# A change to a kernel

A Trainium2 kernel in raw Bass. Each change is traced through the code before it is run; then its result is given, and at the end why.

## The inputs

From the reference program:

~~~python
D_MODEL = 1024
BATCH = 1
SEQ = 512
DEPTH = 1
GRID_W = 64
CTX_LEN = 256
HEAD_DIM = 64
ATTN_HEADS = 8
ATTN_KV_HEADS = 2
GQA_GROUP = ATTN_HEADS // ATTN_KV_HEADS
RET_HEADS = 8
ATTN_WIDTH = ATTN_HEADS * HEAD_DIM
KV_WIDTH = ATTN_KV_HEADS * HEAD_DIM
RET_WIDTH = RET_HEADS * HEAD_DIM
MIX_WIDTH = ATTN_WIDTH + RET_WIDTH
IN_PROJ_WIDTH = ATTN_WIDTH + 2 * KV_WIDTH + 4 * RET_WIDTH
SPLITS = (ATTN_WIDTH, ATTN_WIDTH + KV_WIDTH, ATTN_WIDTH + 2 * KV_WIDTH,
          ATTN_WIDTH + 2 * KV_WIDTH + RET_WIDTH, ATTN_WIDTH + 2 * KV_WIDTH + 2 * RET_WIDTH,
          ATTN_WIDTH + 2 * KV_WIDTH + 3 * RET_WIDTH)
FFN_HIDDEN = -(-8 * D_MODEL // (3 * 256)) * 256
N_MOD = 6
QBLOCK = 128
RET_CHUNK = 128
ROPE_BASE = 10000.0
ATTN_SCALE = HEAD_DIM ** -0.5
EPS = 1e-6
N_MIXERS = 2
N_HY_LAYERS = (DEPTH + N_MIXERS - 1) // N_MIXERS
N_ML_LAYERS = DEPTH // N_MIXERS
SHORT_W = 3
HY_EMB_BANDS = 16
HY_EMB_DIM = 1 + 2 * HY_EMB_BANDS
HY_FILTER_WIDTH = 64
ML_HEADS = 4
def setup_inputs(seed=0):
    out = dict(first_inputs(seed))
    for name, value in second_inputs(seed + 1).items():
        if name != "x":
            out[name + "_2"] = value
    return out
def setup_inputs(seed=0):
    import zlib
    import numpy as np
    out = dict(_drawn_inputs(seed))
    spreads = {}
    factors = {'g_post_mix': 3.685,
     'g_pre_ffn': 2.929,
     'g_post_ffn': 3.753,
     'q_norm_g': 8.0,
     'k_norm_g': 8.0,
     'mod_b_2': 3.708,
     'norm_g_2': 8.0,
     'final_g_2': 19.845,
     'hy_b_in_2': 8.0,
     'hy_sc_b_2': 8.0,
     'hy_f_b1_2': 8.0,
     'hy_f_b2_2': 8.0,
     'hy_f_b3_2': 7.363,
     'hy_freq_2': 8.0,
     'hy_b_out_2': 200.0,
     'ffn_conv_b_2': 58.98}
    for name, (base, spread) in spreads.items():
        noise = np.random.default_rng([zlib.crc32(name.encode()), seed]).standard_normal(out[name].shape)
        drawn = base * np.exp(spread * noise) if base else spread * noise
        out[name] = jnp.asarray(drawn.astype(out[name].dtype))
    for name, factor in factors.items():
        out[name] = (out[name] * factor).astype(out[name].dtype)
    return out
~~~

## The kernel

This version passes the check below. Parts that the changes do not touch are left out, as marked.

~~~python
from contextlib import ExitStack
import numpy as np
import concourse.bass as bass
from concourse import mybir
F32 = mybir.dt.float32
F32R = mybir.dt.float32r
ALU = mybir.AluOpType
ACT = mybir.ActivationFunctionType
P = 128
D = 1024
KT = D // P
L = 512
# ... lines 13 to 60 left out
PHASES = [("mod_a", 4, U1, False), ("w_in", 22, U1, True), ("mod_b", MOD_B, U1, False),
          ("w_out", 8, U1, True), ("ffn_in", 2 * FT, U1, True), ("ffn_out", 16, U2, True),
          ("hy_in", 24, U1, True), ("hy_out", 8, U1, True), ("up", 2 * FT, U1, True), ("down", 16, U2, True)]
# ... lines 64 to 87 left out
def build(nc, xT, ctxT, cols, mats, w, rope, rdist, crow, mod_x, mod_c, posT, fw, fwout, decay, fwd, inv, out):
    def sb(name, at, shape, dt=F32):
        return nc.alloc_sbuf_tensor_at(name, shape, dt, offset=BASE + at)
    with ExitStack() as stack:
# ... lines 92 to 136 left out
        KR = sb("KR", o_r + 38 * K, [P, NPAIR, LA])
# ... lines 138 to 140 left out
        VT = sb("VT", o_t, [P, 2, LA])
# ... lines 142 to 146 left out
        S = sb("S", o_r, [P, 2, 4, NPAIR, P])
# ... lines 148 to 187 left out
        zN = sb("zN", o_r, [P, 4, 512])
# ... lines 189 to 197 left out
        PS = stack.enter_context(nc.psum_tensor("PS", [P, 8, 512], F32))
# ... lines 199 to 256 left out
        k_h, k_hp, k_col, k_f, k_e, k_k = (sem("k_h"), sem("k_hp"), sem("k_col"), sem("k_f"), sem("k_e"),
                                           sem("k_k"))
        k_w, k_max = sem("k_w"), sem("k_max")
        y_b, y_c, y_z, z_tr, z_n, z_f, z_e, z_b, z_y = (
            sem("y_b"), sem("y_c"), sem("y_z"), sem("z_tr"), sem("z_n"), sem("z_f"), sem("z_e"), sem("z_b"),
            sem("z_y"))
        i_mm, i_ev, i_val, i_hi, i_h = sem("i_mm"), sem("i_ev"), sem("i_val"), sem("i_hi"), sem("i_h")
# ... lines 264 to 343 left out
        def _(sp):
# ... lines 345 to 431 left out
            for i in range(8):
                load_static("hy_out", i)
# ... lines 434 to 439 left out
        def split_hi(act, name, i, r=None):
            o, g, n = ORD[name] + i, START[name] + i, WIDTH[name]
            k = 0 if r is None else r
            act.wait_ge(wload[g % RAW], k * 16 + 16 * (g // RAW + 1))
            if o >= 2:
                act.wait_ge(w_done, k * RAW + (o - 1))
            nc.scalar.activation(wsp[:, o % 2, 0, 0:n], wraw[:, g % RAW, 0:n], ACT.Copy).then_inc(w_hi, 1)
        def split_lo(dve, name, i, r=None):
            o, g, n = ORD[name] + i, START[name] + i, WIDTH[name]
            k = 0 if r is None else r
            dve.wait_ge(w_hi, k * RAW + (o + 1))
            nc.vector.tensor_tensor(wsp[:, o % 2, 1, 0:n], wraw[:, g % RAW, 0:n],
                                    wsp[:, o % 2, 0, 0:n].bitcast(F32), ALU.subtract).then_inc(w_lo, 1)
# ... lines 453 to 464 left out
        def _(pe):
# ... lines 466 to 484 left out
            def filter_tile(j):
                c, t, b = j // 4, j % 4, filter_bank(j)
                par, mt = t // 2, t % 2
# ... lines 488 to 491 left out
                for d in range(2):
# ... lines 493 to 495 left out
                    else:
                        mm = nc.tensor.matmul(PS[:, b + d, :], feat[:, mt * 256 + par:(mt + 1) * 256:2],
# ... lines 498 to 518 left out
            def aux(n):
                if n < NV:
# ... lines 521 to 525 left out
                    for t in range(LA // P):
                        dst = PS[:, 6 + t // 4, (t % 4) * P:(t % 4 + 1) * P]
                        if n == 0:
                            tr = nc.tensor.transpose(dst, VT[:, n % 2, t * P:(t + 1) * P], ident[:, :])
                        else:
                            tr = nc.tensor.matmul(dst, VT[:, n % 2, t * P:(t + 1) * P], centre[:, :], start=True,
                                                  stop=True)
                    tr.then_inc(v_tr, 1)
# ... lines 534 to 547 left out
            def key_transposes(i):
# ... lines 549 to 554 left out
                for t in range(NPAIR):
                    tr = nc.tensor.transpose(PS[:, 2, t * P:(t + 1) * P], KR[:, t, j * P:(j + 1) * P],
                                             ident[:, :])
                tr.then_inc(k_tr, 1)
# ... lines 559 to 746 left out
                        pe.wait_ge(w_lo, i * 4 + (ORD[name] + u + 1))
                        if not first:
                            free, base = (free_a, base_a) if u % 2 == 0 else (free_b, base_b)
                            pe.wait_ge(free, i * 2 + (base + u // 2 - 1))
                        split_matmuls(pe, ORD[name] + u, PS[:, u, :], H, range(KT), 0, True, True,
                                      (n_h, normed) if first and u == 0 else None).then_inc(w_done, 1)
                four(0, True)
                with pe.Fori(1, FT // 2) as i:
                    four(i, False)
            def down(name, base_h, free, base):
                def four(i, first, i_last=False):
                    for u in range(4):
                        pe.wait_ge(w_lo, i * 4 + (ORD[name] + u + 1))
                        if not first and u % 2 == 0:
                            pe.wait_ge(free, i * 2 + (base + u // 2 - 1))
                        if name == "ffn_out" and i_last and u == 3:
                            filter_tile(0)
                            filter_tile(1)
                        k0 = u % 2 * FH
                        split_matmuls(pe, ORD[name] + u, PS[:, u // 2, :], hid, range(k0, k0 + FH), k0, u % 2 == 0,
                                      u % 2 == 1, (h_lo, base_h) if first and u < 2 else None).then_inc(w_done, 1)
                four(0, True)
                with pe.Fori(1, 3) as i:
                    four(i, False)
                four(3, False, True)
            pairs("ffn_in", 2 * KT, h_sl, 0, h_val, 0)
            down("ffn_out", 0, n_y, KT)
            total(4)
            def spectrum_part(a, cos_src, sin_src, c, f, b0):
                src = cos_src if a % 2 == 0 else sin_src
                for mt in range(2):
                    mm = nc.tensor.matmul(PS[:, b0 + a, :], fwdt[:, a, mt, f * P:(f + 1) * P],
                                          src[:, (a // 2) * 2 + mt, c * 512:(c + 1) * 512], start=mt == 0,
                                          stop=mt == 1)
                if cos_src is not sin_src and a == 1 and f == 0:
                    for mt in range(2):
                        mm = nc.tensor.matmul(PS[0:1, b0 + a, :], fwdt[:, a, mt, 0:1],
                                              cos_src[:, mt, c * 512:(c + 1) * 512], start=mt == 0, stop=mt == 1)
                return mm
            def filter_spectrum(k, parts):
                for a in parts:
                    if k:
                        pe.wait_ge(k_e, 4 * (k - 1) + a + 1)
                    spectrum_part(a, HP, HM, k // 2, k % 2, 0).then_inc(k_f, 1)
            filter_tile(2)
            filter_tile(3)
            filter_tile(4)
            pe.wait_ge(s_fwd, 16)
            pe.wait_ge(n_y, 2 * KT)
            pe.wait_ge(k_hp, 4)
            filter_spectrum(0, (0,))
            squares_total(5, range(0, 1))
            filter_spectrum(0, (1,))
            squares_total(5, range(1, 3))
            filter_tile(5)
            filter_spectrum(0, (2,))
            squares_total(5, range(3, 5))
            filter_spectrum(0, (3,))
            squares_total(5, range(5, KT))
            filter_tile(6)
            filter_spectrum(1, range(4))
            filter_tile(7)
            pe.wait_ge(k_hp, 8)
            filter_spectrum(2, range(4))
            filter_spectrum(3, range(4))
            def filter_sums():
                pe.wait_ge(k_sum, 2)
                for j in range(KT):
                    mm = nc.tensor.matmul(PS[:, 7, j:j + 1], absum[:, j * P:(j + 1) * P], ones[:, 0:1],
                                          start=True, stop=True)
                mm.then_inc(k_col, 1)
            def hy_unit(n):
                pe.wait_ge(w_lo, ORD["hy_in"] + n + 1)
                if n == 0:
                    pe.wait_ge(k_e, 14)
                elif n >= 2:
                    pe.wait_ge(y_b, n - 1)
# ... lines 824 to 840 stand in the diff
                        pe.wait_ge(z_n, 4 * (k // 2 + 1))
                        if k:
                            pe.wait_ge(z_b, k)
                        else:
                            pe.wait_ge(k_inv, 1)
                    spectrum_part(a, zN, zN, 0, k % 2, 4).then_inc(z_f, 1)
            for n in range(24):
                hy_unit(n)
                if n == 7:
                    filter_sums()
                elif n == 8:
                    z_transposes(0)
                elif n == 9:
                    z_spectrum(0, (0, 1))
                elif n == 10:
                    z_spectrum(0, (2, 3))
                elif n == 12:
                    z_spectrum(1, (0, 1))
                elif n == 13:
                    z_spectrum(1, (2, 3))
                elif n == 16:
                    z_transposes(1)
                elif n == 17:
                    z_spectrum(2, (0, 1))
                elif n == 18:
                    z_spectrum(2, (2, 3))
                elif n == 20:
                    z_spectrum(3, (0, 1))
                elif n == 21:
                    z_spectrum(3, (2, 3))
            pe.wait_ge(s_inv, 16)
            for j in range(KT):
                if j % 4 == 0:
                    pe.wait_ge(z_y, j // 2 + 2)
                    if j == 0:
                        pe.wait_ge(z_n, 8)
                    else:
                        pe.wait_ge(z_b, 4)
                elif j == 2:
                    pe.wait_ge(y_b, 24)
                for par in range(2):
                    for n in range(4):
                        a, f = 2 * par + n // 2, n % 2
                        mm = nc.tensor.matmul(PS[:, inverse_bank(j), par * 256:(par + 1) * 256],
                                              KS[:, j // 4, f, a, (j % 4) * P:(j % 4 + 1) * P], invt[:, a, f, :],
                                              start=n == 0, stop=n == 3)
                mm.then_inc(i_mm, 1)
            for n in range(8):
                pe.wait_ge(w_lo, ORD["hy_out"] + n + 1)
                if n >= 2:
                    pe.wait_ge(o_ev, n - 1)
                split_matmuls(pe, ORD["hy_out"] + n, PS[:, n % 2, :], H, range(KT), 0, True, True,
                              (i_h, 0) if n == 0 else None).then_inc(w_done, 1)
            total(6)
            pairs("up", 4 * KT, h_cv, 0, h_val, FT)
            down("down", FT, n_x, 3 * KT)
            total(7)
        @block.scalar
        def _(act):
            own = Own(act, s_act)
            SC = nc.scalar
            def root(k):
                SC.preload_act_table_set("natural_log_exp_and_others")
                if k in PE_SUMS:
                    act.wait_ge(n_acc, acc_base(k + 1))
                else:
                    act.wait_ge(n_ss, totals(k))
                if k >= 2:
                    last_tile(act, k - 1)
                SC.activation(rtmp[:, :], PS[:, 6, :], ACT.Ln, bias=col("eps")).then_inc(n_rt, 1)
                act.wait_ge(n_rt, k + 1)
                SC.activation(rstd[:, :], rtmp[:, :], ACT.Exp, scale=-0.5).then_inc(n_rs, 1)
            def square(q, src, n=L):
                if q >= 2:
                    act.wait_ge(n_acc, acc_base(q // KT) + q % KT - 1)
                SC.activation(sqb[:, q % 2, 0:n], src, ACT.Square).then_inc(n_sq, 1)
            def high(k, kt, dst, shift, n=L):
                wait_tile(act, k, kt)
                SC.activation(dst, tb[:, (k * KT + kt) % 4, 0:n], ACT.Identity, bias=shift).then_inc(n_hi, 1)
            def mod_col(chunk, kt, which=0):
                a = DER["mod"] + 2 * (KT * chunk + kt) + which
                return dert[:, a:a + 1]
            def mod2_col(chunk, kt):
                return der("mod2", KT * chunk + kt)
            act.wait_ge(s_cols, 16)
            SC.activation(der("silu_c", 0, 3 * KT), col("c", 0, 3 * KT), ACT.Silu).then_inc(silu_c, 1)
            act.wait_ge(s_crow, 32)
            for v in range(2):
                SC.activation(crow_t[:, v, :], crow_t[:, v, :], ACT.Silu).then_inc(crow_on, 1)
            SC.activation(der("lg_f", 0, 8), col("dec_f", 0, 8), ACT.Exp).then_inc(m_lg, 1)
            SC.activation(der("lg_b", 0, 8), col("dec_b", 0, 8), ACT.Exp).then_inc(m_lg, 1)
            SC.activation(der("lg_p", 0, 8), col("dec_p", 0, 8), ACT.Exp).then_inc(m_lg, 1)
            act.wait_ge(s_x, 32)
            for kt in range(KT):
                square(kt, X[:, kt, :])
            act.wait_ge(s_xc, 16)
            for kt in range(KT):
                square(KT + kt, Xc[:, kt, :], LC)
            SC.preload_act_table_set("natural_log_exp_and_others")
            act.wait_ge(n_acc, KT)
            SC.activation(rtmp[:, :], PS[:, 6, :], ACT.Ln, bias=col("eps")).then_inc(n_rt, 1)
            act.wait_ge(n_acc, 2 * KT)
            SC.activation(accc[:, :], PS[:, 5, 0:LC], ACT.Ln, bias=col("eps")).then_inc(n_rt, 1)
            act.wait_ge(n_rt, 1)
            act.wait_ge(n_rt, 2)
            SC.activation(rstd[:, :], rtmp[:, :], ACT.Exp, scale=-0.5).then_inc(n_rs, 1)
            SC.activation(rstdc[:, :], accc[:, :], ACT.Exp, scale=-0.5).then_inc(n_rs, 1)
            act.wait_ge(m_arg, 1)
            SC.activation(der("kd", 0, 32), der("kd", 0, 32), ACT.Exp).then_inc(r_kd, 1)
            SC.activation(der("gam", 0, 8), der("lg_p", 0, 8), ACT.Exp, scale=float(P)).then_inc(r_kd, 1)
            split_hi(act, "w_in", 0)
            split_hi(act, "w_in", 1)
            for kt in range(KT):
                high(0, kt, H[:, 0, kt, :], mod_col(0, kt))
            for kt in range(KT):
                high(1, kt, Hc[:, 0, kt, :], mod_col(0, kt, 1), LC)
            def filter_sine(l):
                act.wait_ge(f_arg, l + 1)
                SC.activation((fh if l < 2 else feat)[:, :], fa[:, :], ACT.Sin).then_inc(f_sin, 1)
            def root_of_head(m):
                if not normed_head(m):
                    return
                act.wait_ge(q_ss, 1 if m == NV else m - NQA + 2)
                if m == NV:
                    own(SC.activation(RT[:, L:LA], PS[:, 6, 0:LC], ACT.Ln, bias=col("eps")))
                else:
                    act.wait_ge(q_done, rope_count(m))
                own(SC.activation(RT[:, 0:L], PS[:, 5, :], ACT.Ln, bias=col("eps")))
                w_ = LA if m == NV else L
                SC.activation(RT[:, 0:w_], RT[:, 0:w_], ACT.Exp, scale=-0.5).then_inc(q_rt, 1)
            for n in range(22):
                act.wait_ge(w_done, ORD["w_in"] + n + 1)
                if n + 2 < 22:
                    split_hi(act, "w_in", n + 2)
# ... lines 975 to 978 left out
                if n < NV:
                    if n >= 2:
                        act.wait_ge(v_tr, n - 1)
                    own(SC.activation(VT[:, n % 2, 0:L], lat, ACT.Copy))
                    SC.activation(VT[:, n % 2, L:LA], ctx, ACT.Copy).then_inc(q_ev, 1)
# ... lines 984 to 990 left out
                if normed_head(n):
                    g = col("k_g") if n == NV else col("q_g")
                    own(SC.activation(SQ[:, 0:L], lat, ACT.Square))
                    if n == NV:
                        own(SC.activation(SQ[:, L:LA], ctx, ACT.Square))
                        own(SC.activation(RU[:, n % 2, L:LA], ctx, ACT.Copy, scale=g))
                    SC.activation(RU[:, n % 2, 0:L], lat, ACT.Copy, scale=g).then_inc(q_ev, 1)
                elif n < NG:
                    own(SC.activation(KR[:, n - 6, L:LA], ctx, ACT.Copy, scale=HD**-0.5))
                    SC.activation(RU[:, n % 2, 0:L], lat, ACT.Copy, scale=HD**-0.5).then_inc(q_ev, 1)
                elif n < NQA:
                    SC.activation(G[:, n - NG, :], lat, ACT.Silu).then_inc(q_ev, 1)
                else:
                    SC.activation(RU[:, n % 2, 0:L], lat, ACT.Copy).then_inc(q_ev, 1)
# ... lines 1005 to 1015 left out
                elif n in (18, 19):
# ... lines 1017 to 1019 left out
                    SC.activation(Kst[own_rows, e, :], KA[own_rows, :], ACT.Copy).then_inc(a_kh, 1)
                elif n == 20:
                    for e in range(2):
                        own_rows, _ = head_rows(e)
                        SC.activation(K2[own_rows, e, :], KA[own_rows, :], ACT.Copy).then_inc(a_kh, 1)
            def query_high(t):
# ... lines 1026 to 1031 left out
                for e in range(2):
                    own_rows, _ = head_rows(e)
                    SC.activation(q_high(t, e)[own_rows, :], QA[own_rows, t, :], ACT.Copy).then_inc(a_qh, 1)
            def ret_out(t):
# ... lines 1036 to 1039 left out
                SC.activation(QR[:, t, :], out_bank(t), ACT.Copy).then_inc(r_o, 1)
# ... lines 1041 to 1046 left out
            def gn_high(t):
                act.wait_ge(g_val, t + 1)
                SC.activation(H[:, 0, 4 + t, :], G[:, t, :], ACT.Copy).then_inc(g_hi, 1)
            def shift_high(h):
# ... lines 1051 to 1053 left out
                SC.activation(q_low(t, e)[other, :], PS[other, 4, :], ACT.Copy).then_inc(a_mh, 1)
# ... lines 1055 to 1068 left out
            def att_high(t):
                act.wait_ge(a_o, 2 * (t + 1))
                SC.activation(H[:, 0, t, :], R[:, t % 2, :], ACT.Copy).then_inc(a_h, 1)
# ... lines 1072 to 1089 left out
            for h in range(8):
# ... lines 1091 to 1104 left out
                if h == 7:
                    split_hi(act, "w_out", 0)
# ... lines 1107 to 1112 left out
                else:
                    split_hi(act, "w_out", 1)
            inverse_sum(7)
            att_high(3)
            for n in range(8):
                act.wait_ge(w_done, ORD["w_out"] + n + 1)
                if n + 2 < 8:
                    split_hi(act, "w_out", n + 2)
                square(2 * KT + n, PS[:, n % 2, :])
                SC.activation(Ym[:, n, :], PS[:, n % 2, :], ACT.Copy).then_inc(n_y, 1)
            split_hi(act, "ffn_in", 0)
# ... lines 1124 to 1128 left out
            split_hi(act, "ffn_in", 1)
            for kt in range(KT):
                high(3, kt, H[:, 0, kt, :], mod_col(3, kt))
            act.wait_ge(s_crow, 48)
            SC.activation(crow_t[:, 1, :], crow_t[:, 1, :], ACT.Silu).then_inc(crow_on, 1)
            def ffn_four(i, first, last):
                for u in range(4):
                    act.wait_ge(w_done, i * 4 + (ORD["ffn_in"] + u + 1))
                    if not (last and u >= 2):
                        split_hi(act, "ffn_in", u + 2, i)
                    else:
                        split_hi(act, "ffn_out", u - 2)
                    j = u // 2
                    if u % 2 == 0:
                        if not first or u == 2:
                            act.wait_ge(h_val, i * 2 + j)
                        SC.activation(sl[:, j, :], PS[:, u, :], ACT.Silu).then_inc(h_sl, 1)
                    else:
                        act.wait_ge(h_val, i * 2 + (j + 1))
                        SC.activation(hid[:, 0, i * 2 + j, :], hv[:, j, :], ACT.Copy).then_inc(h_hi, 1)
            ffn_four(0, True, False)
            with act.Fori(1, FT // 2 - 1) as i:
                ffn_four(i, False, False)
            ffn_four(FT // 2 - 1, False, True)
            def down_four(i, last):
                for u in range(4):
                    act.wait_ge(w_done, i * 4 + (ORD["ffn_out"] + u + 1))
                    if not (last and u >= 2):
                        split_hi(act, "ffn_out", u + 2, i)
                    j = u // 2
                    if u % 2:
                        act.wait_ge(n_acc, i * 2 + (acc_base(4) + j - 1))
                        SC.activation(sqb[:, j, :], PS[:, j, :], ACT.Square).then_inc(n_sq, 1)
                        SC.activation(Y[:, i * 2 + j, :], PS[:, j, :], ACT.Copy).then_inc(n_y, 1)
            act.wait_ge(h_lo, FT)
            with act.Fori(0, 3) as i:
                down_four(i, False)
            down_four(3, True)
            split_hi(act, "hy_in", 0)
            act.wait_ge(m_rd, MOD_B + MOD_C)
            root(4)
            def squares(kts):
                for kt in kts:
                    act.wait_ge(n_x, KT + kt + 1)
                    square(5 * KT + kt, X[:, kt, :])
            def spectrum_out(k, parts=range(4)):
                if k >= 2:
                    act.wait_ge(k_k, k - 1)
                for a in parts:
                    act.wait_ge(k_f, 4 * k + a + 1)
                    SC.activation(kE[:, k % 2, a, :], PS[:, a, :], ACT.Copy).then_inc(k_e, 1)
            def highs(kts):
                for kt in kts:
                    high(5, kt, H[:, 0, kt, :], mod2_col(0, kt))
            def absolute(c):
                cs = slice(c * 512, (c + 1) * 512)
                SC.activation(HP[:, :, cs], HP[:, :, cs], ACT.Abs)
                SC.activation(HM[:, :, cs], HM[:, :, cs], ACT.Abs).then_inc(k_abs, 1)
            squares(range(0, 3))
            squares(range(3, 5))
            spectrum_out(0, (0, 1))
            squares(range(5, 7))
            spectrum_out(0, (2,))
            squares(range(7, KT))
            spectrum_out(0, (3,))
            root(5)
            split_hi(act, "hy_in", 1)
            highs(range(0, 2))
            highs(range(2, 4))
            spectrum_out(1, (0, 1))
            highs(range(4, 6))
            spectrum_out(1, (2, 3))
            highs(range(6, KT))
            spectrum_out(2)
            spectrum_out(3)
            absolute(0)
            act.wait_ge(y_c, 1)
            def hy_unit(n):
# ... lines 1207 to 1212 stand in the diff
                if 2 <= n < 18:
                    act.wait_ge(y_z, n // 2)
                SC.activation(ca[:, n % 2, :], PS[:, n % 2, :], ACT.Identity, bias=der("mx", n),
                              scale=col("hy_sc_w", 3 * n + 1)).then_inc(y_b, 1)
            def z_tokens(c):
                if c:
# ... lines 1219 to 1225 stand in the diff
                for a in range(2):
                    act.wait_ge(z_f, 4 * k + a + 1)
                    SC.activation(zE[:, a, :], PS[:, 4 + a, :], ACT.Copy).then_inc(z_e, 1)
            for n in range(24):
                hy_unit(n)
                if n == 1:
                    absolute(1)
                elif n == 8:
                    act.wait_ge(k_max, 2)
                    act.wait_ge(k_k, 4)
                    z_tokens(0)
                elif n == 9:
                    z_even(0)
                elif n == 12:
                    z_even(1)
                elif n == 16:
                    z_tokens(1)
                elif n == 17:
                    z_even(2)
                elif n == 20:
                    z_even(3)
            act.wait_ge(y_c, 25)
            def inv_high(j):
                act.wait_ge(i_val, j + 1)
                SC.activation(H[:, 0, j, :], yv[:, j % 2, :], ACT.Copy).then_inc(i_hi, 1)
            for j in range(KT):
                act.wait_ge(i_mm, j + 1)
                if j >= 2:
                    act.wait_ge(i_val, j - 1)
                SC.activation(yt[:, j % 2, :].rearrange("p (m r) -> p r m", r=2),
                              PS[:, inverse_bank(j), :].rearrange("p (r m) -> p r m", r=2), ACT.Copy,
                              scale=der("inv_norm", j)).then_inc(i_ev, 1)
# ... lines 1258 to 1265 stand in the diff
                    split_hi(act, "hy_out", n + 2)
                if n >= 2:
                    act.wait_ge(n_x, 2 * KT + n - 1)
                SC.activation(hyt[:, n % 2, :], PS[:, n % 2, :], ACT.Identity, bias=der("p_hy", n),
                              scale=dert[:, DER["mod2"] + 2 * KT + n:DER["mod2"] + 2 * KT + n + 1]).then_inc(o_ev, 1)
                if n:
                    act.wait_ge(n_x, 2 * KT + n)
                    square(6 * KT + n - 1, X[:, n - 1, :])
            act.wait_ge(n_x, 3 * KT)
            square(7 * KT - 1, X[:, KT - 1, :])
            split_hi(act, "up", 0)
            root(6)
            split_hi(act, "up", 1)
            for kt in range(KT):
                high(6, kt, H[:, 0, kt, :], mod2_col(3, kt))
            def up_high(i, j):
                act.wait_ge(h_val, i * 2 + (FT + j + 1))
                SC.activation(hid[:, 0, i * 2 + j, :], hv[:, j % 2, :], ACT.Copy).then_inc(h_hi, 1)
            def up_four(i, first, last):
                for u in range(4):
                    act.wait_ge(w_done, i * 4 + (ORD["up"] + u + 1))
                    j = u // 2
                    if u % 2 == 0:
                        SC.activation(der("taps", 9 * j, 9), colt[:, bass.ds(i * 18 + (COL["conv_w"] + 9 * j), 9)],
                                      ACT.Copy).then_inc(h_tp, 1)
                        SC.activation(cva[:, j, :, :].rearrange("p a b -> p (a b)"), PS[:, u, :], ACT.Copy,
                                      scale=colt[:, bass.ds(i * 18 + (COL["conv_w"] + 9 * j + 4), 1)]).then_inc(h_ct, 1)
                    if not (last and u >= 2):
                        split_hi(act, "up", u + 2, i)
                    else:
                        split_hi(act, "down", u - 2)
                    if u % 2 == 0:
                        if not (first and u == 0):
                            up_high(i, j - 1)
                    else:
                        act.wait_ge(h_cv, i * 2 + (j + 1))
                        act.wait_ge(h_val, i * 2 + (FT + j - 1))
                        SC.activation(sl[:, j, :], cva[:, j, :, :].rearrange("p a b -> p (a b)"), ACT.Silu,
                                      bias=colt[:, bass.ds(i * 2 + (COL["conv_b"] + j), 1)]).then_inc(h_sl, 1)
            up_four(0, True, False)
            with act.Fori(1, FT // 2 - 1) as i:
                up_four(i, False, False)
            up_four(FT // 2 - 1, False, True)
            up_high(FT // 2 - 1, 1)
            act.wait_ge(h_lo, 2 * FT)
            def last_four(i, last):
                for u in range(4):
                    act.wait_ge(w_done, i * 4 + (ORD["down"] + u + 1))
                    if not (last and u >= 2):
                        split_hi(act, "down", u + 2, i)
                    j = u // 2
                    if u % 2:
                        act.wait_ge(n_x, i * 2 + (3 * KT + j + 1))
                        act.wait_ge(n_acc, i * 2 + (acc_base(7) + j - 1))
                        SC.activation(sqb[:, j, :], X[:, i * 2 + j, :], ACT.Square).then_inc(n_sq, 1)
            with act.Fori(0, 3) as i:
                last_four(i, False)
            last_four(3, True)
            root(7)
        @block.gpsimd
        def _(pool):
            own = Own(pool, s_pool)
            PL = nc.gpsimd
            def sums(k, n=L, kts=range(KT)):
                for kt in kts:
                    if kt == KT - 1 and k in LAST_ON_PE:
                        continue
                    q = k * KT + kt
                    pool.wait_ge(n_sq, q + 1)
                    if kt == 0:
                        if k > 2:
                            pool.wait_ge(n_ss, totals(k - 1))
                        PL.tensor_copy(acc_of(k), sqb[:, q % 2, 0:n]).then_inc(n_acc, 1)
                    else:
                        pool.wait_ge(n_acc, acc_base(k) + kt)
                        PL.tensor_tensor(acc_of(k), acc_of(k), sqb[:, q % 2, 0:n], ALU.add).then_inc(n_acc, 1)
            def abs_sum(c):
                cs = slice(c * 512, (c + 1) * 512)
                pool.wait_ge(k_max, c + 1)
                pool.wait_ge(y_z, 1 + c)
# ... lines 1346 to 1386 left out
        def _(dve):
# ... lines 1388 to 1469 left out
            split_lo(dve, "w_in", 0)
            lows(0, 0, H, lambda kt: mod_col(0, kt), X, "a_mix")
            scaled(1, Xc, "a_ctx", (0, 1, 2, 3), LC)
            split_lo(dve, "w_in", 1)
# ... lines 1474 to 1525 left out
            for n in range(23):
                if n + 2 < 22:
                    split_lo(dve, "w_in", n + 2)
# ... lines 1529 to 1717 left out
            split_lo(dve, "w_out", 0)
            split_lo(dve, "w_out", 1)
# ... lines 1720 to 1725 left out
            for n in range(2, 8):
                split_lo(dve, "w_out", n)
            split_lo(dve, "ffn_in", 0)
# ... lines 1729 to 1732 left out
            split_lo(dve, "ffn_in", 1)
            lows(3, 2 * KT, H, lambda kt: mod_col(3, kt), X, "a_ffn", range(5, KT))
            def ffn_four(i, first, last):
                for u in range(4):
                    if not (last and u >= 2):
                        split_lo(dve, "ffn_in", u + 2, i)
                    else:
                        split_lo(dve, "ffn_out", u - 2)
# ... lines 1741 to 1766 left out
            for i in range(4):
                for u in range(4):
                    if i * 4 + u < 14:
                        split_lo(dve, "ffn_out", u + 2, i)
# ... lines 1771 to 1795 left out
            def filter_spectra(k):
                c, f = k // 2, k % 2
                ke = kE[:, k % 2, :, :]
                dve.wait_ge(k_e, 4 * (k + 1))
# ... lines 1800 to 1811 left out
            split_lo(dve, "hy_in", 0)
# ... lines 1813 to 1818 left out
            split_lo(dve, "hy_in", 1)
# ... lines 1820 to 1827 left out
            def hy_unit(n):
                if n + 2 < 24:
                    split_lo(dve, "hy_in", n + 2)
# ... lines 1831 to 1833 left out
                stt(part if n < 16 else X0[:, n - 16, :], cb_[:, n % 2, 2:L + 2], col("hy_sc_w", 3 * n + 2),
                    part).then_inc(y_c, 1)
                if n < 16 and n % 2:
                    dve.wait_ge(y_c, n + 2)
                    VE.tensor_tensor(Z[:, n // 2, :], ca[:, 0, :], ca[:, 1, :], ALU.mult).then_inc(y_z, 1)
            def z_sums(k):
                dve.wait_ge(z_e, 2 * (k + 1))
                dve.wait_ge(z_f, 4 * (k + 1))
                for part in range(2):
                    VE.tensor_tensor(zs[:, part, :], zE[:, part, :], PS[:, 6 + part, :], ALU.add)
                VE.tensor_tensor(zs[:, 2, :], zE[:, 0, :], PS[:, 6, :], ALU.subtract)
                VE.tensor_tensor(zs[:, 3, :], zE[:, 1, :], PS[:, 7, :], ALU.subtract).then_inc(z_b, 1)
                dve.wait_ge(z_b, k + 1)
            def z_row(k):
                kk = KS[:, k // 2, 0, :, :]
                S_z, W_z, S_k, W_k = zs[0:1, 1, :], zs[0:1, 3, :], kk[0:1, 1, :], kk[0:1, 3, :]
                VE.tensor_tensor(row[0:1, :], S_z, W_k, ALU.mult)
                VE.tensor_tensor(zp[0][0:1, :], W_z, S_k, ALU.mult)
                VE.tensor_tensor(row[32:33, :], S_z, S_k, ALU.mult)
                own(VE.tensor_tensor(zp[0][32:33, :], W_z, W_k, ALU.mult))
                VE.tensor_tensor(row[0:1, :], row[0:1, :], zp[0][0:1, :], ALU.add)
                own(VE.tensor_tensor(row[32:33, :], row[32:33, :], zp[0][32:33, :], ALU.subtract))
            def z_products(k, d):
                f = k % 2
                kk = KS[:, k // 2, f, :, :]
                z_re, z_im, k_re, k_im = zs[:, 2 * d, :], zs[:, 2 * d + 1, :], kk[:, 2 * d, :], kk[:, 2 * d + 1, :]
                re, im = zp[2 * d][:, :], zp[2 * d + 1][:, :]
                VE.tensor_tensor(re, z_re, k_re, ALU.mult)
                own(stt(im, z_im, 1.0 if f else col("not_first"), k_im, ALU.mult, ALU.mult))
                VE.tensor_tensor(re, re, im, ALU.subtract)
                VE.tensor_tensor(z_re, z_re, k_im, ALU.mult)
                own(VE.tensor_tensor(z_im, z_im, k_re, ALU.mult))
                own(VE.tensor_tensor(z_re, z_re, z_im, ALU.add))
            def z_final(k):
                f = k % 2
                kk = KS[:, k // 2, f, :, :]
                VE.tensor_tensor(kk[:, 0, :], zp[0][:, :], zp[2][:, :], ALU.add)
                VE.tensor_tensor(kk[:, 2, :], zp[0][:, :], zp[2][:, :], ALU.subtract)
                VE.tensor_tensor(kk[:, 1, :], zs[:, 0, :], zs[:, 2, :], ALU.add)
                ins = VE.tensor_tensor(kk[:, 3, :], zs[:, 0, :], zs[:, 2, :], ALU.subtract)
                if f == 0:
                    own(ins)
                    VE.tensor_copy(kk[0:1, 1, :], row[0:1, :])
                    ins = VE.tensor_copy(kk[0:1, 3, :], row[32:33, :])
                ins.then_inc(z_y, 1)
                dve.wait_ge(z_y, k + 1)
            for n in range(24):
                hy_unit(n)
                if n == 1:
                    magnitudes(0)
                elif n == 3:
                    magnitudes(1)
                elif n == 8:
                    dve.wait_ge(k_col, 1)
                    VE.reciprocal(der("inv_norm", 0, KT), PS[:, 7, 0:KT]).then_inc(k_inv, 1)
                elif n == 10:
                    z_sums(0)
                elif n == 11:
                    z_row(0)
                elif n == 12:
                    z_products(0, 0)
                elif n == 13:
                    z_products(0, 1)
                elif n == 14:
                    z_final(0)
                    z_sums(1)
                elif n == 15:
                    z_products(1, 0)
                elif n == 16:
                    z_products(1, 1)
                elif n == 17:
                    z_final(1)
                elif n == 18:
                    z_sums(2)
                elif n == 19:
                    z_row(2)
                elif n == 20:
# ... lines 1911 to 1923 stand in the diff
                                 ALU.subtract).then_inc(i_h, 1)
            for j in range(KT):
                dve.wait_ge(i_ev, j + 1)
                own(stt(yt[:, j % 2, :], Z[:, j, :], col("hy_bias", j), yt[:, j % 2, :]))
                if j >= 2:
                    dve.wait_ge(i_h, j - 1)
                VE.tensor_tensor(yv[:, j % 2, :], yt[:, j % 2, :], X0[:, j, :], ALU.mult).then_inc(i_val, 1)
# ... lines 1931 to 1937 stand in the diff
                    split_lo(dve, "hy_out", n + 2)
                dve.wait_ge(o_ev, n + 1)
                VE.tensor_tensor(X[:, n, :], X[:, n, :], hyt[:, n % 2, :], ALU.add).then_inc(n_x, 1)
            split_lo(dve, "up", 0)
            scaled(6, X, "a_ffn2", (0, 1, 2, 3))
            lows(6, 4 * KT, H, lambda kt: mod2_col(3, kt), X, "a_ffn2", range(0, 5))
            split_lo(dve, "up", 1)
            lows(6, 4 * KT, H, lambda kt: mod2_col(3, kt), X, "a_ffn2", range(5, KT))
            def up_low(i, j):
                dve.wait_ge(h_hi, i * 2 + (FT + j + 1))
                VE.tensor_tensor(hid[:, 1, i * 2 + j, :], hv[:, j % 2, :], hid[:, 0, i * 2 + j, :].bitcast(F32),
                                 ALU.subtract).then_inc(h_lo, 1)
            def up_four(i, first, last):
                for u in range(4):
                    if not (last and u >= 2):
                        split_lo(dve, "up", u + 2, i)
                    else:
                        split_lo(dve, "down", u - 2)
                    j = u // 2
                    if u % 2 == 0:
                        dve.wait_ge(h_tp, i * 2 + (j + 1))
                        dve.wait_ge(h_ct, i * 2 + (j + 1))
                        gate = PS[:, u, :].rearrange("p (a b) -> p a b", b=GRID_W)
                        for tap in SIDE_TAPS:
                            (ty, tx), (fy, fx) = shifted(tap)
                            ins = stt(cva[:, j, ty, tx], gate[:, fy, fx], der("taps", 9 * j + tap), cva[:, j, ty, tx])
                            if tap != SIDE_TAPS[-1]:
                                own(ins)
                        ins.then_inc(h_cv, 1)
                        if not (first and u == 0):
                            up_low(i, j - 1)
                    else:
                        dve.wait_ge(w_done, i * 4 + (ORD["up"] + u + 1))
                        dve.wait_ge(h_sl, i * 2 + (FT + j + 1))
                        dve.wait_ge(h_lo, i * 2 + (FT + j - 1))
                        VE.tensor_tensor(hv[:, j, :], PS[:, u, :], sl[:, j, :], ALU.mult).then_inc(h_val, 1)
            own.enter(0, 2 * (len(SIDE_TAPS) - 1))
            up_four(0, True, False)
            with dve.Fori(1, FT // 2 - 1) as i:
                own.repeat(i)
                up_four(i, False, False)
            own.leave(FT // 2 - 1)
            up_four(FT // 2 - 1, False, True)
            up_low(FT // 2 - 1, 1)
            def last_four(i, last):
                for u in range(4):
                    if not (last and u >= 2):
                        split_lo(dve, "down", u + 2, i)
                    j = u // 2
                    if u % 2:
                        dve.wait_ge(w_done, i * 4 + (ORD["down"] + u + 1))
                        stt(X[:, i * 2 + j, :], PS[:, j, :],
                            dert[:, bass.ds(i * 2 + (DER["mod2"] + 5 * KT + j), 1)],
                            X[:, i * 2 + j, :]).then_inc(n_x, 1)
            with dve.Fori(0, 3) as i:
                last_four(i, False)
            last_four(3, True)
            dve.wait_ge(n_rs, 8)
            for kt in range(KT):
                stt(Y[:, kt, :], X[:, kt, :], col("g_final", kt), rstd[:, :], ALU.mult, ALU.mult).then_inc(n_fin, 1)
def tables():
    f32 = np.float32
    m = np.zeros((4, P, P), f32)
    m[0] = 1.0 / D
    i = np.arange(P)
    m[1] = (i[:, None] // HD == i[None, :] // HD) / f32(HD)
    m[2] = i[:, None] == (i[None, :] // HD) * HD + (i[None, :] + HALF) % HD
    m[3] = np.eye(P)
    n_freq = HD // 4
    inv_freq = (f32(10000.0) ** (-np.arange(n_freq, dtype=f32) / f32(n_freq))).astype(f32)
    tok = np.arange(L)
    ang = np.concatenate([(tok // GRID_W).astype(f32)[:, None] * inv_freq, (tok % GRID_W).astype(f32)[:, None] * inv_freq],
                         axis=1).T
    ang = np.tile(ang, (4, 1))
    sign = np.where(i % HD < HALF, -1.0, 1.0).astype(f32)[:, None]
    rope = np.stack([np.cos(ang), np.sin(ang) * sign], 1).astype(f32)
# ... lines 2014 to 2022 left out
    tokens = [np.arange(256 * mt, 256 * mt + 256)[par::2] for par in range(2) for mt in range(2)]
# ... lines 2024 to 2051 left out
def kernel(**a):
# ... lines 2053 to 2070 left out
    weights = dict(
        mod_a=first[:RAW], mod_b=rows[:MOD_B], w_in=units(w_in, order),
        w_out=units(w_out), ffn_in=units(a["w_ffn_in"][0], pair_order), ffn_out=half_units(a["w_ffn_out"][0]),
        hy_in=units(a["hy_w_in_2"][0], hy_order), hy_out=units(a["hy_w_out_2"][0]),
# ... lines 2075 to 2119 left out
~~~

## The check

Each version is built for the chip and then run in the instruction-level simulator with its race detector on. The run must end, and the outputs must be finite and agree with the reference within bounds. A version can fail by a data race, a semaphore race, a deadlock, NaN or inf, wrong values, a read of memory that it has not written, or a refusal by the build. The simulator fills memory that was never written with NaN and refuses most reads of bytes that still belong to an earlier tile. The race detector takes semaphore waits and drains, with what follows from them, as order. Queue order serves between TensorE's matmuls and transposes, except in the row-tile case below; on another engine it does not order a compute instruction's write after an earlier compute instruction's read, whatever the distance. It also counts as data races, when nothing orders them, two engines on one PSUM bank and 32-partition quadrant, reads included; two matmuls from different row tiles of one tiling mode into one bank and quadrant; and two Pool instructions in which different Q7 cores both read or both write the same 16 partitions, the cores being counted from each operand's start partition. A wait on an engine's compute instruction covers its earlier compute instructions. Most reads of SBUF or PSUM bytes last written under another tensor's name are refused, padding included.

## Change 1, to the kernel above

~~~diff
--- before.py
+++ after.py
@@ -824,17 +824,19 @@
                 split_matmuls(pe, ORD["hy_in"] + n, PS[:, n % 2, :], H, range(KT), 0, True, True,
                               (n_h, 3 * KT) if n == 0 else None).then_inc(w_done, 1)
             def z_transposes(c):
-                pe.wait_ge(y_z, 4 * (c + 1))
-                for g in range(4 * c, 4 * c + 4):
-                    par, mt = g // 2 % 2, g % 2
-                    if g >= 2:
-                        pe.wait_ge(z_n, g - 1)
-                    else:
-                        pe.wait_ge(k_e, 16)
-                    for j in range(4):
-                        tr = nc.tensor.transpose(PS[:, 2 + g % 2, j * P:(j + 1) * P],
+                if c:
+                    pe.wait_ge(z_n, 4)
+                    pe.wait_ge(z_b, 2)
+                else:
+                    pe.wait_ge(k_e, 16)
+                for j in range(4):
+                    pe.wait_ge(y_z, 4 * c + j + 1)
+                    for g in range(4):
+                        par, mt = g // 2, g % 2
+                        tr = nc.tensor.transpose(PS[:, 2 + g, j * P:(j + 1) * P],
                                                  Z[:, 4 * c + j, mt * 256 + par:(mt + 1) * 256:2], ident[:, :])
-                    tr.then_inc(z_tr, 1)
+                        if j == 3:
+                            tr.then_inc(z_tr, 1)
             def z_spectrum(k, parts):
                 for a in parts:
                     if a == 0:
@@ -1207,6 +1209,8 @@
                 act.wait_ge(w_done, ORD["hy_in"] + n + 1)
                 if n + 2 < 24:
                     split_hi(act, "hy_in", n + 2)
+                else:
+                    split_hi(act, "hy_out", n - 22)
                 if n >= 2:
                     act.wait_ge(y_c, n)
                 SC.activation(cb_[:, n % 2, 1:L + 1], PS[:, n % 2, :], ACT.Identity, bias=col("hy_b_in", n))
@@ -1219,7 +1223,7 @@
                     act.wait_ge(z_f, 8)
                 for g in range(4 * c, 4 * c + 4):
                     act.wait_ge(z_tr, g + 1)
-                    SC.activation(zN[:, g % 4, :], PS[:, 2 + g % 2, :], ACT.Copy).then_inc(z_n, 1)
+                    SC.activation(zN[:, g % 4, :], PS[:, 2 + g % 4, :], ACT.Copy).then_inc(z_n, 1)
             def z_even(k):
                 if k:
                     act.wait_ge(z_b, k)
@@ -1258,8 +1262,6 @@
                 if j:
                     inv_high(j - 1)
             inv_high(KT - 1)
-            split_hi(act, "hy_out", 0)
-            split_hi(act, "hy_out", 1)
             for n in range(8):
                 act.wait_ge(w_done, ORD["hy_out"] + n + 1)
                 if n + 2 < 8:
@@ -1911,13 +1913,14 @@
                     z_products(2, 0)
                 elif n == 21:
                     z_products(2, 1)
+                    z_final(2)
                 elif n == 22:
-                    z_final(2)
                     z_sums(3)
                 elif n == 23:
                     z_products(3, 0)
             z_products(3, 1)
             z_final(3)
+            split_lo(dve, "hy_out", 0)
             def inv_low(j):
                 dve.wait_ge(i_hi, j + 1)
                 VE.tensor_tensor(H[:, 1, j, :], yv[:, j % 2, :], H[:, 0, j, :].bitcast(F32),
@@ -1931,7 +1934,6 @@
                 if j:
                     inv_low(j - 1)
             inv_low(KT - 1)
-            split_lo(dve, "hy_out", 0)
             split_lo(dve, "hy_out", 1)
             for n in range(8):
                 if n + 2 < 8:
~~~

### Trace

1. Hunks in order.
 - PE `z_transposes`: loops become j outer, g inner. Targets change from banks 2–3 to banks 2–5, the waits change (`y_z`, `z_n`, `z_b`, `k_e`), and `z_tr` is raised at j == 3.
 - ACT `hy_unit`: `split_hi` of hy_out 0 and 1 added at n = 22 and 23 (`wsp`, `w_hi`, `wload`).
 - ACT `z_tokens`: reads `PS[:, 2 + g % 4, :]`.
 - ACT: the two `split_hi` calls after the inverse loop are removed.
 - DVE: `z_final(2)` moves from n = 22 to n = 21, and `split_lo` hy_out 0 moves before the inverse loop.
 - DVE: `split_lo` hy_out 0 is removed from after that loop; hy_out 1 stays there.

2. Bank mapping. For c = 0, g runs 0..3 and PE writes banks 2, 3, 4, 5. ACT's g runs 0..3 and reads `2 + g % 4` = 2, 3, 4, 5. For c = 1, PE's local g is 0..3 again; ACT's g is 4..7, with g % 4 = 0..3, the same banks. Source parity was `g // 2 % 2`; with local g it is `g // 2`, giving 0, 0, 1, 1, the same values. The destination zN slot `g % 4` is unaltered. Values agree.

3. `z_tr` counts. At j == 3 the increments come for g = 0, 1, 2, 3, so z_tr goes 1..4, then 5..8 for c = 1. ACT waits `z_tr, g + 1`, which for bank 2 + g names the last of its four transposes; the earlier three precede it on PE, and the Trainium skill's PSUM page says matmuls start and complete in program order. While ACT reads bank 2, PE may still write banks 3–5. Those are different banks, so no collision.

4. Does interleaving four banks spoil data? Each transpose writes its own 128 columns. `first_mm` clears bits and not bytes, and the PSUM page calls four transposes packed in one bank fine because nothing accumulates. Column slices j * P are disjoint, so no data is lost.

5. Are banks 4 and 5 free at c = 0? Earlier users are filter tiles (`PS[:, b + d, :]`, with `filter_bank` left out). PE waits `k_hp, 8` before `filter_spectrum(2, ...)`, and that spectrum reads HP and HM; for those operands to be complete, all eight tiles must have been read out of PSUM. `filter_sums` uses bank 7 and `root(5)` reads bank 6. The spectra use banks 0–3, and `pe.wait_ge(k_e, 16)` covers the last ACT copy, k = 3, a = 3. hy_in units use banks 0 and 1. Nothing printed still reads 4 or 5.

6. Who writes banks 4 and 5 next? `z_spectrum(0, (0, 1))` at n = 9 writes `PS[:, 4 + a, :]`. For a == 0 it first runs `pe.wait_ge(z_n, 4 * (k // 2 + 1))` = 4, so ACT has read all four banks. a = 1 follows on the same queue. For k = 2 the value is 8, after the second token copies. Both overwrites are ordered.

7. Banks 4 and 5 at c = 1. They hold the k = 1 spectrum, a = 0, 1, read by ACT in `z_even(1)`, which raises z_e to 4. DVE's `z_sums(1)` waits `z_e, 2 * (k + 1)` = 4 and raises z_b to 2; PE waits `z_b, 2`. That chain orders ACT's reads before the transposes. Banks 2 and 3 were last read by ACT with z_n at 4, also waited for. `z_sums` reads only banks 6 and 7.

8. Could the new z_b wait hang? `z_sums(1)` runs at DVE n = 14, needing z_f 8 (PE n = 13) and z_e 4 (ACT n = 12). PE asks at n = 16. y_z 8 comes from DVE n = 15, after `z_sums(1)`, so z_b adds no later demand. For c = 0, y_z 4 comes at DVE n = 7 while PE is at n = 8; DVE n = 8 then waits `k_col, 1`, issued by PE at n = 7. No cycle.

9. zN reuse at c = 1. Context shows `act.wait_ge(z_f, 8)`, i.e. both k = 0 and k = 1 spectra have read zN. Only the bank index changed, so the slots stay protected.

10. Inverse start. j = 0 waits `z_n, 8`, j = 2 waits `y_b, 24`, j = 4 waits `z_b, 4`. `inverse_bank` is left out, but z_n 8 means every transpose bank has been read, and z_b 4 covers the last spectrum reads of banks 4–7, since `z_sums(3)` waits z_e and z_f. The added use of 4 and 5 ends before `z_spectrum(2)`. No new exposure.

11. Early `split_hi`, hy_out 0, at ACT n = 22. With B = ORD["hy_in"], o = B + 24 and the wait is w_done ≥ B + 23, the very count ACT has just waited for. It covers the old matmul readers of slot o % 2 (unit 22); PE waited w_lo for that unit, so DVE's read of the slot is covered too. At n = 23, o = B + 25 needs w_done ≥ B + 24, equally just met. w_hi stays in order: hy_in 23 is split at n = 21, then hy_out 0 and 1.

12. Can its `wload` wait hang? SP's lines before the hy_out loads are left out. By n = 22 PE has passed `z_spectrum(3, (2, 3))`, since w_done B + 23 comes after it. No printed line makes a load depend on work behind ACT n = 22.

13. DVE `split_lo` hy_out 0 after `z_final(3)` waits w_hi B + 25, given by ACT at n = 22. ACT reaches that with w_done B + 23, whose PE unit needs w_lo B + 23 (DVE n = 20) and y_b 21. No loop back to `z_final(3)`. w_lo order: hy_in 23 at DVE n = 21, hy_out 0, then hy_out 1. The low half's slot was last read by unit 22, finished through w_hi behind w_done. Raw data is read by both splits before w_lo rises. Settled.

14. PE's hy_out 0 waits w_lo B + 25, and unit 1 waits B + 26, both before use. ACT's hy_out 2 at n = 0 of the output loop still waits for w_done. Removed calls took only their own waits with them.

15. `z_final(2)` directly after `z_products(2, 1)`: are its inputs complete? The last line there is `own(VE.tensor_tensor(z_re, z_re, z_im, ALU.add))`; `Own` is left out, but `z_products(3, 1)` is followed directly by `z_final(3)`, and `z_products` itself relies on that call as a completion wait (z_im is read right after its own). A wait covers earlier DVE work, hence zp[2]. The d = 0 results and `row` came earlier with their own waits. z_y still rises 3 then 4, and `dve.wait_ge(z_y, 3)` precedes `z_sums(3)` overwriting zs. PE's first demand is z_y 2, then 4.

16. Legality: transposes go to fp32 PSUM, ACT copies PSUM to SBUF, DVE subtracts in SBUF; no operand kinds are new. The riskiest new access is the transposes into banks 4 and 5, closed at c = 1 by `pe.wait_ge(z_b, 2)` and afterwards by `pe.wait_ge(z_n, 4 * (k // 2 + 1))`. The forecast is a pass, with the unseen SP order and `filter_bank` as remaining doubt.

Verdict before the run: it passes the check (chance of passing: 88 in 100).

### Result

The version failed with a data race.

~~~text
PsumBankConflict: PSUM bank conflict (core 0): PE WRITE(PS) and the earlier Activation READ(PS) both use PSUM bank 0, partitions 0-31, and nothing orders them: the earlier instruction is Activation instruction #536 and engine PE is only synchronized with Activation instructions through #535.
Prior Instruction I-6295 : ACT Activation wait:S[i_val]>=1 out=[dt.float32@yt_154_set:[[1024, 128], [1, 2], [2, 256]]] in=[dt.float32@PS_set:[[4096, 128], [1, 512]], 0, dt.float32@dert_50_set+253:[[358, 128], [1, 1]], 0] func=ActivationFunctionType.Copy  update:S[i_ev]++1
Current Instruction I-4211 :  PE Matmult wait:S[i_h]>=1 out=[dt.float32@PS_set:[[4096, 128], [1, 512]]] in=[dt.float32r@H_59_set:[[8192, 128], [1, 512]], dt.float32r@wsp_58_set:[[5632, 128], [1, 128]]] start_tensor_calc=True stop_tensor_calc=False tile_size=(128, 128) tile_position=(0, 0) 
~~~

## Trying a fix

PE's write is the first matmul of hy_out unit 0, to `PS[:, 0, :]`, waiting `i_h` 1. The earlier read is ACT's inverse copy waiting `i_val` 1; `act.wait_ge(i_val, j - 1)` makes that j = 2, so `inverse_bank(2)` is 0. PE's `i_h` 1 comes from `inv_low(0)`, after `inv_high(0)`, which ACT issues just before the j = 2 copy: #535 against #536. The old `split_lo` of hy_out 0 followed `inv_low(KT - 1)`, so its `w_lo` ordered every copy; moving it before the loop lost that. PE needs `i_ev` 3 before unit 0. Restoring the split would undo the change. Unit 1's split still follows all of `inv_low`. The inverse matmuls never wait on `i_ev`, so the other tiles likely have other banks.

~~~diff
--- before.py
+++ after.py
@@ -890,4 +890,6 @@
             for n in range(8):
                 pe.wait_ge(w_lo, ORD["hy_out"] + n + 1)
+                if n == 0:
+                    pe.wait_ge(i_ev, 3)
                 if n >= 2:
                     pe.wait_ge(o_ev, n - 1)
~~~

`i_ev` 3 is raised by the j = 2 copy itself, so bank 0 is free when unit 0 starts. PE has then issued all inverse matmuls, and ACT and DVE reach that copy without PE's `hy_out` units, so no cycle arises. Later `i_ev` increments follow the counted ones on ACT. The remaining risk is the left-out `split_matmuls`: its `i_h` waits must now cover each H tile, since `w_lo` no longer does. Chance of passing: 90 in 100.

The patched version passed the check.

The run confirms that an order on `i_ev` 3 removes the reported conflict and that no second fault shows in the check; the patched version was not run on a chip. The wait cures the fault and keeps all the early `hy_out` splits, the two high ones and the low one; PE's unit 0 gives up only a start before the j = 2 copy ends. "Restoring the split would undo the change" is too wide: it would undo only the early `split_lo` of `hy_out` 0. That `split_matmuls` waits on `i_h` for each H tile rests on left-out lines: the message shows that wait on the first matmul only. The banks of the other inverse tiles rest on the left-out `inverse_bank`.

## Why change 1 failed

The rule is the check's and the Trainium skill's PSUM page's: two engines on one bank and 32-partition quadrant need an order. Before the change the late `w_lo` of `hy_out` 0 gave it.

A run on a chip could go wrong too: if the two accesses overlap, the page gives `PSUM_COLLISION` and wrong reads, and if the matmul comes first, it overwrites a result not yet copied. Not run on a chip.

The trace in hindsight. Step 14 went wrong: "Removed calls took only their own waits with them." It took the calls' own waits as the whole loss, without asking what their place on the ACT and DVE queues ordered for PE.

Step 13 checked the early `split_lo` only for deadlock, `w_lo` order and reuse of the weight buffers. Step 10 quoted "j = 2 waits `y_b, 24`" but did not carry that bank forward to `PS[:, n % 2, :]`, whose n < 2 case has no `o_ev` wait.

Following `(i_h, 0)` back to its producers would have shown that the start of unit 0 had no order after the j = 2 copy. Step 16 therefore ranked the wrong access as riskiest. The bank 2–5 steps are not contradicted by the patched version, whose only difference is the added wait.

To carry over. When a weight split is hoisted past a loop, list what the consumer's wait on it used to cover on the producer queues, and check that the consumer's PSUM bank is still ordered after its last reader; a first output tile with no evacuation wait deserves this most.
